# A change to a kernel

A Trainium2 kernel in raw Bass. Each change is traced through the code before it is run; then its result is given, and at the end why.

## The inputs

From the reference program:

~~~python
D_MODEL = 1024
BATCH = 1
SEQ = 512
DEPTH = 2
DEC_BATCH = 8
DEC_SEQ = 8
PAST_LEN = 4096
PAGE_SIZE = 128
D_MIX = D_MODEL
LRU_WIDTH = D_MIX // 4
LRU_BLOCKS = 4
LRU_BLOCK_W = LRU_WIDTH // LRU_BLOCKS
LRU_CONV_W = 4
LRU_C = 8.0
SC_WIDTH = D_MIX // 4
SC_CONV_W = 3
MLA_HEADS = 8
QK_NOPE = 64
QK_ROPE = 32
V_HEAD = (D_MIX - LRU_WIDTH - SC_WIDTH) // MLA_HEADS
Q_LORA = 256
KV_LORA = 128
ROPE_THETA = 10000.0
Q_BLOCK = 128
SM_SCALE = (QK_NOPE + QK_ROPE) ** -0.5
N_IN = 2 * LRU_WIDTH + 3 * SC_WIDTH + Q_LORA + KV_LORA + QK_ROPE
N_GROUPS = 4
EXPERTS_PER_GROUP = 4
N_EXPERTS = N_GROUPS * EXPERTS_PER_GROUP
TOP_K = 2
D_FF_EXPERT = D_MODEL // 4
ALPHA = (2 * DEPTH) ** 0.25
BETA = (8 * DEPTH) ** -0.25
LN_EPS = 1e-5
RMS_EPS = 1e-6
kernel_name = "hymba_rglru_sconv_mla_hmoe_step"
~~~

The reference program's inputs, by name, type and shape:

~~~text
x_prompt: float32 [1, 512, 1024]
x_sample: float32 [8, 8, 1024]
cache_ckv: float32 [2, 320, 128, 128]
cache_krope: float32 [2, 320, 128, 32]
state_lru_h: float32 [2, 8, 256]
state_lru_conv: float32 [2, 8, 3, 256]
state_sconv: float32 [2, 8, 2, 256]
page_table: int32 [8, 32]
w_in: float32 [2, 1024, 1696]
lru_conv_w: float32 [2, 4, 256]
lru_conv_b: float32 [2, 256]
lru_gate_x_w: float32 [2, 4, 64, 64]
lru_gate_x_b: float32 [2, 256]
lru_gate_a_w: float32 [2, 4, 64, 64]
lru_gate_a_b: float32 [2, 256]
lru_lambda: float32 [2, 256]
sc_conv_w: float32 [2, 3, 256]
q_norm_g: float32 [2, 256]
kv_norm_g: float32 [2, 128]
w_uq: float32 [2, 256, 768]
w_uk: float32 [2, 128, 8, 64]
w_uv: float32 [2, 128, 8, 64]
w_out: float32 [2, 1024, 1024]
ln_mix_g: float32 [2, 1024]
ln_mix_b: float32 [2, 1024]
router_group_w: float32 [2, 1024, 4]
router_group_b: float32 [2, 4]
router_expert_w: float32 [2, 1024, 16]
router_expert_b: float32 [2, 16]
w_gate: float32 [2, 16, 1024, 256]
w_up: float32 [2, 16, 1024, 256]
w_down: float32 [2, 16, 256, 1024]
ln_ffn_g: float32 [2, 1024]
ln_ffn_b: float32 [2, 1024]
~~~

## The kernel

This version passes the check below. Parts that the changes do not touch are left out, as marked.

~~~python
from contextlib import ExitStack
import numpy as np
import concourse.bass as bass
from concourse import mybir
F32 = mybir.dt.float32
I32 = mybir.dt.int32
ALU = mybir.AluOpType
ACT = mybir.ActivationFunctionType
AX = mybir.AxisListType.X
P = 128
D = 1024
DEPTH = 2
SEQ = 512
NB = 8
NS = 8
NTOK = SEQ + NB * NS
TILES = 5
HALF = NTOK // 2
KC = D // P
W = 256
NH, NOPE, ROPE, VH = 8, 64, 32, 64
QK = NOPE + ROPE
QL, R = 256, 128
PAST, PAGE = 4096, 128
KEYS_ROW = 8
# ... lines 26 to 28 left out
NE, FF = 16, 256
C = 128
SCALE = QK ** -0.5
# ... lines 32 to 37 stand in the diff
LA = 3 + SEQ + NB * (3 + NS)
LZ = 2 + SEQ + NB * (2 + NS)
LP = 604
# ... lines 41 to 48 stand in the diff
LOADS = [10, 9, 9, 9, 10, 10]
# ... lines 50 to 55 left out
def rows(t):
    return P if t < 4 else NTOK - SEQ
def cols(t):
    return slice(P * t, P * t + rows(t))
# ... lines 60 to 67 left out
    def __init__(self, eng, sem, base=0):
        self.eng, self.sem, self.base, self.n = eng, sem, base, 0
# ... lines 70 to 72 left out
    def settle(self):
        self.eng.wait_ge(self.sem, self.base + self.n)
    def link(self, ins):
        self(ins)
        self.settle()
def build(nc, a, o):
    ctx = ExitStack()
    with ctx:
        def sb(name, shape, dt=F32):
            return ctx.enter_context(nc.sbuf_tensor(name, shape, dt))
        lasting = {}
        for name in ["x_loaded", "table_loaded", "const_loaded", "xs_zeroed", "zero_ready",
                     "dve_start", "layer_end", "layer_go"]:
            lasting[name] = ctx.enter_context(nc.semaphore(name))
        x_loaded, table_loaded, const_loaded = (lasting[n] for n in ["x_loaded", "table_loaded", "const_loaded"])
        xs_zeroed, zero_ready = (lasting[n] for n in ["xs_zeroed", "zero_ready"])
        dve_start, layer_end, layer_go = (lasting[n] for n in ["dve_start", "layer_end", "layer_go"])
# ... lines 90 to 95 stand in the diff
            s = ctx.enter_context(nc.semaphore(name))
            per_layer.append(s)
            return s
        dve_own, act_own = sem("dve_own"), sem("act_own")
        held = sem("held")
        par_loaded, uq_loaded, uk_loaded = sem("par_loaded"), sem("uq_loaded"), sem("uk_loaded")
        gatew_loaded, rout_loaded, kvg_loaded, ln_loaded = sem("gatew_loaded"), sem("rout_loaded"), sem("kvg_loaded"), sem("ln_loaded")
        xt_made, xt_act, xt_dve = sem("xt_made"), sem("xt_act"), sem("xt_dve")
# ... lines 104 to 110 left out
        kn_made, kn_taken, v_made, v_taken, kr_ready = sem("kn_made"), sem("kn_taken"), sem("v_made"), sem("v_taken"), sem("kr_ready")
# ... lines 112 to 118 stand in the diff
        ql_made, ql_taken, qr_ready, q4_loaded = sem("ql_made"), sem("ql_taken"), sem("qr_ready"), sem("q4_loaded")
# ... lines 120 to 126 left out
        olt_made, olt_taken = sem("olt_made"), sem("olt_taken")
# ... lines 128 to 137 stand in the diff
        dn_made, ye_act, ye_dve = sem("dn_made"), sem("ye_act"), sem("ye_dve")
# ... lines 139 to 141 left out
        v_used, out_stored, states_stored = sem("v_used"), sem("out_stored"), sem("states_stored")
# ... lines 143 to 145 left out
        X = sb("X", [P, TILES, D])
        xt_mem = sb("xt_mem", [P, KC * NTOK])
        ring = sb("ring", [P, RING, SLAB])
        catT = sb("catT", [P, KC, NTOK])
# ... lines 150 to 157 left out
        wr = sb("wr", [P, KC, 20])
        par = sb("par", [P, 2, NPAR])
        kvg = sb("kvg", [P, R])
        rbias = sb("rbias", [P, 20])
        const = sb("const", [P, NCONST])
        zero = sb("zero", [P, 256])
        arena = sb("arena", [P, 17800])
        small = sb("small", [P, 64])
        first_row = sb("first_row", [P, 1])
        idx_f = sb("idx_f", [P, NB * CHUNKS])
        idx_i = sb("idx_i", [P, NB * CHUNKS], I32)
        PN = sb("PN", [P, PAIRS * 64])
# ... lines 170 to 175 stand in the diff
        QTp = xt_mem[0:QK, 0:NH * SEQ].rearrange("p (h t) -> p h t", h=NH)
        QTs = xt_mem[0:QK, NH * SEQ:KC * NTOK].rearrange("p (h t) -> p h t", h=NH)
# ... lines 178 to 186 left out
        ident = const[:, C_ID:C_ID + P]
        tri = const[:, C_TRI:C_TRI + P]
        ones = const[:, C_ONE:C_ONE + P]
        mask = const[:, C_MASK:C_MASK + SEQ]
        mask_new = const[:, C_NEW:C_NEW + PAIRS * 64]
# ... lines 192 to 199 stand in the diff
        at = [0]
        def take(n):
            at[0] += n
            assert at[0] <= 17800, at[0]
            return arena[:, at[0] - n:at[0]]
        def v3(ap, k):
            return ap.rearrange("p (a b) -> p a b", a=k)
# ... lines 207 to 227 left out
        kv_at = at[0]
# ... lines 229 to 237 left out
        VV = v3(take(2 * D), 2)
        xe_at = at[0]
        XE = v3(take(2 * D), 2)
        XET = take(2 * D).rearrange("p (b k n) -> p b k n", b=2, k=KC)
        SG = v3(take(2 * 2 * C), 2)
        HT = take(2 * 2 * C).rearrange("p (b k n) -> p b k n", b=2, k=2)
        YE = v3(take(2 * D), 2)
# ... lines 245 to 251 stand in the diff
        MC, RS = small[0:64, 32:33], small[0:64, 33:34]
# ... lines 253 to 259 stand in the diff
        def slot_of(e_half, par_, k):
# ... lines 261 to 285 left out
        def _(sp):
# ... lines 287 to 293 left out
            with sp.Fori(0, DEPTH) as l:
# ... lines 295 to 374 left out
                sp.wait_ge(scattered, l * (16 * 2 * TILES) + 16 * 2 * TILES)
# ... lines 376 to 382 left out
                with sp.Fori(0, 6) as i:
                    moe_step(2 * i + 1, 1)
# ... lines 385 to 390 stand in the diff
# ... lines 391 to 397 left out
                for q in range(2):
                    sp.wait_ge(ye_stored[q], 16 * NE // 2)
# ... lines 400 to 430 left out
        def _(pool):
            pool.memset(zero[:, :], 0.0).then_inc(zero_ready, 1)
            with pool.Fori(0, DEPTH) as l:
                pool.dma_start(table, a["page_table"].partition_broadcast(P)).then_inc(table_loaded, 16)
                def gather(u):
# ... lines 436 to 440 left out
                    pool.indirect_dma_start(out=kv_slot(u), out_offset=None, in_=a["cache"],
                                            in_offset=bass.IndirectOffsetOnAxis(ap=idx_i[:, col:col + 1], axis=0)
# ... lines 443 to 448 left out
# ... lines 449 to 469 stand in the diff
                pool.drain()
                pool.sem_clear(layer_range)
                pool.sem_inc(layer_go, 1)
        @block.scalar
        def _(act):
            with act.Fori(0, DEPTH) as l:
# ... lines 476 to 485 left out
                def xt_copy(n, tiles=range(TILES)):
                    for t in tiles:
                        act.wait_ge(xt_made, 10 * n + 2 * t + 1)
                        act.activation(xT[:, 0:4, cols(t)], v3(PS[:, 4 * n + (2 * t) % 4, :], 4)[:, :, 0:rows(t)], ACT.Copy
                                       ).then_inc(xt_act, 1)
# ... lines 491 to 609 left out
                for n in range(1, HALVES + 1):
# ... lines 611 to 615 left out
                    if n == 1:
                        act.wait_ge(ptn_made, 1)
                        act.activation(PTN, PS[0:64, 7, :], ACT.Copy).then_inc(ptn_taken, 1)
# ... lines 619 to 644 stand in the diff
                def silu(e, q):
                    act.wait_ge(gu_made, e + 1)
                    act.activation(SG[:, q, :], PS[:, 2 + q, 0:2 * C], ACT.Silu).then_inc(silu_ready, 1)
                def ye_copy(e, q, wait_store):
# ... lines 649 to 651 left out
                    act.activation(YE[:, q, 0:512], PS[:, 4 + 2 * q, :], ACT.Copy).then_inc(ye_act, 1)
# ... lines 653 to 670 left out
                with act.If(n_over > 0):
                    with act.Fori(0, n_over) as i:
# ... lines 673 to 675 left out
                        act.activation(SG[:, 0, :], PS[:, 2, 0:2 * C], ACT.Silu).then_inc(ov_act, 1)
                        act.wait_ge(ov_pe, 3 * i + 3)
                        act.wait_ge(ye_stored[0], 16 * NE // 2)
                        act.activation(YE[:, 0, 0:512], PS[:, 4, :], ACT.Copy).then_inc(ov_act, 1)
                norms(1)
                act.drain()
                act.sem_inc(layer_end, 1)
                act.wait_ge(layer_go, l + 1)
        @block.vector
        def _(dve):
# ... lines 686 to 694 stand in the diff
                own = Own(dve, dve_own)
                def xt_copy(n, tiles=range(TILES)):
                    for t in tiles:
                        dve.wait_ge(xt_made, 10 * n + 2 * t + 2)
                        dve.tensor_copy(xT[:, 4:8, cols(t)], v3(PS[:, 4 * n + (2 * t + 1) % 4, :], 4)[:, :, 0:rows(t)]
                                        ).then_inc(xt_dve, 1)
# ... lines 701 to 932 left out
                for q in range(2):
# ... lines 934 to 1074 stand in the diff
                def h_mul(e, q):
                    dve.wait_ge(silu_ready, e + 1)
                    dve.tensor_tensor(HT[:, q, :, :], v3(SG[:, q, :], 2), v3(PS[:, 2 + q, 2 * C:4 * C], 2), ALU.mult).then_inc(h_ready, 1)
# ... lines 1078 to 1100 left out
                with dve.If(n_over > 0):
                    with dve.Fori(0, n_over) as i:
# ... lines 1103 to 1105 left out
                        dve.tensor_tensor(HT[:, 0, :, :], v3(SG[:, 0, :], 2), v3(PS[:, 2, 2 * C:4 * C], 2), ALU.mult).then_inc(ov_dve, 1)
                        dve.wait_ge(ov_pe, 3 * i + 3)
# ... lines 1108 to 1129 stand in the diff
        @block.tensor
        def _(pe):
# ... lines 1132 to 1150 stand in the diff
# ... lines 1151 to 1389 left out
                def values():
# ... lines 1391 to 1393 left out
                    ins.then_inc(yc_made, 1)
# ... lines 1395 to 1446 stand in the diff
                        for i in range(4):
                            ins = pe.transpose(PS[:, half, P * i:P * i + C], src[:, 4 * half + i::KC], ident)
                        if ins_sem is xet_made or half == 1:
# ... lines 1450 to 1524 left out
def _constants():
# ... lines 1526 to 1534 left out
    pos = np.concatenate([np.arange(SEQ), PAST + np.arange(NB * NS) % NS, np.zeros(64)]).astype(np.float32)
    freqs = np.float32(10000.0) ** (-np.arange(16, dtype=np.float32) / np.float32(16))
    ang = pos[:, None] * freqs[None, :]
    both = np.concatenate([np.cos(ang), np.sin(ang)], 1).reshape(TILES, P, 32)
# ... lines 1539 to 1547 stand in the diff
# ... lines 1548 to 1592 left out
    for k, shape in _OUTS:
# ... lines 1594 to 1597 left out
~~~

## The check

Each version is built for the chip and then run in the instruction-level simulator with its race detector on. The run must end, and the outputs must be finite and agree with the reference within bounds. A version can fail by a data race, a semaphore race, a deadlock, NaN or inf, wrong values, a read of memory that it has not written, or a refusal by the build. The simulator fills memory that was never written with NaN and refuses most reads of bytes that still belong to an earlier tile.

## Change 1, to the kernel above

~~~diff
--- before.py
+++ after.py
@@ -32,6 +32,8 @@
 ALPHA = (2 * DEPTH) ** 0.25
 LN_EPS, RMS_EPS = 1e-5, 1e-6
 MORE = (NTOK - 1) // C
+ORDER = [0, 1, 2, 4, 3]
+EARLY = 3
 OVER = 2 * NTOK // (C + 1)
 SLOTS = (NE + OVER) * C
 NEG = -1e30
@@ -41,8 +43,8 @@
 P_CW, P_CB, P_GXB, P_GAB, P_LAM, P_SW, P_QG, P_H0, P_CS, P_SS = 0, 4, 5, 6, 7, 8, 11, 12, 20, 44
 NPAR = 60
 ST_H, ST_C, ST_S, NST = 0, 9, 36, 54
-C_ID, C_TRI, C_ONE, C_MASK, C_NEW, C_CS, C_SEL, C_P16, C_VAL, C_PRI, C_EC, C_GAP, C_IOTA, NCONST = np.cumsum(
-    [0, 128, 128, 128, 512, 256, 160, 8, 1, 5, 4, 16, 16, 16]).tolist()
+C_ID, C_TRI, C_ONE, C_MASK, C_NEW, C_CS, C_SEL, C_P16, C_LIM, C_PRI, C_EC, C_GAP, C_IOTA, NCONST = np.cumsum(
+    [0, 128, 128, 128, 512, 256, 160, 8, 1, 4, 16, 16, 16, 16]).tolist()
 RING = 6
 SLAB = KC * W
 FIRST_E = 12
@@ -90,6 +92,7 @@
         ring_loaded = [ctx.enter_context(nc.semaphore(f"ring_loaded{i}")) for i in range(RING)]
         kv_loaded = [ctx.enter_context(nc.semaphore(f"kv_loaded{i}")) for i in range(KVS)]
         scattered = ctx.enter_context(nc.semaphore("scattered"))
+        scattered2 = ctx.enter_context(nc.semaphore("scattered2"))
         g_loaded = [ctx.enter_context(nc.semaphore(f"g_loaded{i}")) for i in range(4)]
         per_layer = []
         def sem(name):
@@ -112,7 +115,6 @@
         loga_ready, expa_ready, mult2_ready, mult_ready = sem("loga_ready"), sem("expa_ready"), sem("mult2_ready"), sem("mult_ready")
         lam_exp, lam_ln = sem("lam_exp"), sem("lam_ln")
         st_ready, st_made, st_taken = sem("st_ready"), sem("st_made"), sem("st_taken")
-        mixed_ab = sem("mixed_ab")
         s_made, s_taken, nm_ready, p_ready = sem("s_made"), sem("s_taken"), sem("nm_ready"), sem("p_ready")
         pt_made, pt_taken, pv_made, o_ready, ot_made, ot_taken = (
             sem("pt_made"), sem("pt_taken"), sem("pv_made"), sem("o_ready"), sem("ot_made"), sem("ot_taken"))
@@ -128,10 +130,9 @@
         yc_made, yc_act, yc_dve = sem("yc_made"), sem("yc_act"), sem("yc_dve")
         y_made, y_taken = sem("y_made"), sem("y_taken")
         var_ready, std_ready, x_ready = sem("var_ready"), sem("std_ready"), sem("x_ready")
-        rt_made, lg_ready, re_ready, le_ready, ree_ready = (
-            sem("rt_made"), sem("lg_ready"), sem("re_ready"), sem("le_ready"), sem("ree_ready"))
-        m_ready, pos_made, slots_ready = sem("m_ready"), sem("pos_made"), sem("slots_ready")
-        ax_ready = sem("ax_ready")
+        x1_made, x1_taken = sem("x1_made"), sem("x1_taken")
+        rt_made, lg_ready, re_ready = sem("rt_made"), sem("lg_ready"), sem("re_ready")
+        m_ready, pos_made, early_ready, slots_ready = sem("m_ready"), sem("pos_made"), sem("early_ready"), sem("slots_ready")
         xe_loaded = [sem("xe_loaded0"), sem("xe_loaded1")]
         xet_made, xet_act, xet_dve = sem("xet_made"), sem("xet_act"), sem("xet_dve")
         gu_made, silu_ready, h_ready = sem("gu_made"), sem("silu_ready"), sem("h_ready")
@@ -170,6 +171,8 @@
         stat = sb("stat", [P, 48])
         w12 = sb("w12", [P, 2, TILES])
         slot_i = sb("slot_i", [P, 2, TILES], I32)
+        slot_a = sb("slot_a", [P, 2, EARLY], I32)
+        slot_b = sb("slot_b", [P, 2, EARLY], I32)
         over_i = sb("over_i", [1, 1 + OVER], I32)
         PS = ctx.enter_context(nc.psum_tensor("PS", [P, 8, 512], F32))
         xT = xt_mem[:, :].rearrange("p (c t) -> p c t", c=KC)
@@ -192,8 +195,8 @@
         cs = const[:, C_CS:C_CS + 160].rearrange("p (t n) -> p t n", t=TILES)
         sel = const[:, C_SEL:C_SEL + PAGES_CH]
         p16 = const[:, C_P16:C_P16 + 1]
-        valid = const[:, C_VAL:C_VAL + TILES]
-        pri = const[:, C_PRI:C_PRI + 4]
+        limits = const[:, C_LIM:C_LIM + MORE]
+        pri = const[:, C_PRI:C_PRI + NE]
         first_slot = const[:, C_EC:C_EC + NE]
         gap = const[:, C_GAP:C_GAP + NE]
         iota = const[0:1, C_IOTA:C_IOTA + OVER]
@@ -245,7 +248,23 @@
         g_at = at[0]
         take(4 * D)
         G = [v3(arena[:, at_:at_ + 2 * D], 2) for at_ in (g_at, g_at + 2 * D, xe_at, xe_at + 2 * D)]
-        rt = take(1200)
+        rt_at = [g_at]
+        def r_take(n):
+            rt_at[0] += n
+            assert rt_at[0] <= kv_at, rt_at[0]
+            return arena[:, rt_at[0] - n:rt_at[0]]
+        def r5(n):
+            return v3(r_take(TILES * n), TILES)
+        GE, EL, EQ, POSF, DG = r5(4), r5(NE), r5(NE), r5(NE), r5(5)
+        MM = r_take(3 * TILES * NE).rearrange("p (k t e) -> p k t e", k=3, t=TILES)
+        GEA = v3(r_take(EARLY * NE), EARLY)
+        PICK = r_take(2 * TILES * NE)
+        SC = v3(r_take(8 * TILES), 8)
+        SL = v3(r_take(2 * TILES), 2)
+        OTC = v3(r_take(NE * MORE), NE)
+        OT, INC, OB, CUM = r_take(NE + 1), r_take(NE + 1), r_take(NE), r_take(NE)
+        OVF = r_take(1 + OVER)[0:1, :]
+        OVT = PICK[0:1, 0:OVER * NE].rearrange("p (i e) -> p i e", i=OVER)
         SSQ, RST = small[:, 0:10], small[:, 10:20]
         sp8, lam_t = small[:, 20:22], small[:, 22:26]
         MX, NM = small[:, 26:29], small[:, 29:32]
@@ -253,7 +272,7 @@
         BN = sb("BN", [P, 2, 16])
         LSUM = sb("LSUM", [P, 4, NH])
         RL = sb("RL", [P, 4, NH])
-        eps = sb("eps", [P, 2])
+        eps = sb("eps", [P, 3])
         HS = sb("HS", [P, 2, NB])
         xs = nc.dram_tensor("xs", (SLOTS, D), F32, kind="Internal").ap()
         ys = nc.dram_tensor("ys", (SLOTS, D), F32, kind="Internal").ap()
@@ -385,6 +404,8 @@
                     moe_step(2 * i + 2, 0)
                 moe_step(13, 1)
                 moe_step(14, 0, load_x=False, load_gu=False)
+                sp.wait_ge(scattered2, l * (16 * 2 * EARLY) + 16 * 2 * EARLY)
+                sp.sem_inc(held, 1)
                 n_over = sp.value_load(over_i[0:1, 0:1], min_val=0, max_val=OVER)
                 def next_slabs(early, ns):
                     with sp.If((n_over < 1) if early else (n_over > 0)):
@@ -449,21 +470,33 @@
                 pool.wait_ge(states_stored, 1)
                 for u in range(KVS_RING, KV_USES):
                     gather(u)
+                def scatter(idx, p, k, signal, **limit):
+                    t = ORDER[p]
+                    pool.indirect_dma_start(out=xs, out_offset=bass.IndirectOffsetOnAxis(ap=idx[0:rows(t), k, p:p + 1], axis=0),
+                                            in_=X[0:rows(t), t, :], in_offset=None, **limit).then_inc(signal, 16)
+                pool.wait_ge(early_ready, 1)
+                pool.wait_ge(xs_zeroed, 32)
+                pool.wait_ge(x_ready, EARLY)
+                for p in range(EARLY):
+                    for k in range(2):
+                        scatter(slot_a, p, k, scattered, bounds_check=SLOTS - 1, oob_is_err=False)
                 pool.wait_ge(slots_ready, 1)
-                pool.wait_ge(xs_zeroed, 32)
                 pool.wait_ge(x_ready, TILES)
-                for t in range(TILES):
+                for p in range(EARLY, TILES):
                     for k in range(2):
-                        pool.indirect_dma_start(out=xs, out_offset=bass.IndirectOffsetOnAxis(ap=slot_i[0:rows(t), k, t:t + 1], axis=0),
-                                                in_=X[0:rows(t), t, :], in_offset=None).then_inc(scattered, 16)
+                        scatter(slot_i, p, k, scattered)
+                pool.wait_ge(slots_ready, 2)
+                for p in range(EARLY):
+                    for k in range(2):
+                        scatter(slot_b, p, k, scattered2, bounds_check=SLOTS - 1, oob_is_err=False)
                 pool.wait_ge(ov_done, 1)
-                for t in range(TILES):
-                    if t >= 4:
-                        pool.wait_ge(v_used, t - 3)
+                for p, t in enumerate(ORDER):
+                    if p >= 4:
+                        pool.wait_ge(v_used, p - 3)
                     for k in range(2):
-                        pool.indirect_dma_start(out=G[t % 4][0:rows(t), k, :], out_offset=None, in_=ys,
-                                                in_offset=bass.IndirectOffsetOnAxis(ap=slot_i[0:rows(t), k, t:t + 1], axis=0)
-                                                ).then_inc(g_loaded[t % 4], 16)
+                        pool.indirect_dma_start(out=G[p % 4][0:rows(t), k, :], out_offset=None, in_=ys,
+                                                in_offset=bass.IndirectOffsetOnAxis(ap=slot_i[0:rows(t), k, p:p + 1], axis=0)
+                                                ).then_inc(g_loaded[p % 4], 16)
                 pool.wait_ge(x_ready, 2 * TILES)
                 pool.wait_ge(layer_end, l * 4 + 4)
                 pool.sem_inc(held, 1)
@@ -619,26 +652,32 @@
                     if n % 2 == 1:
                         weights(n // 2)
                         o0_copy(n - 1)
-                def norms(n, tiles=range(TILES)):
-                    for t in tiles:
-                        r = rows(t)
-                        act.wait_ge(var_ready, n * TILES + t + 1)
-                        act.activation(BN[0:r, t % 2, 14:15], BN[0:r, t % 2, 13:14], ACT.Sqrt, bias=eps[0:r, 1:2]
+                def norms(n, places=range(TILES)):
+                    for p in places:
+                        r = rows(ORDER[p])
+                        act.wait_ge(var_ready, n * TILES + p + 1)
+                        act.activation(BN[0:r, p % 2, 14:15], BN[0:r, p % 2, 13:14], ACT.Sqrt, bias=eps[0:r, 1 + n:2 + n]
                                        ).then_inc(std_ready, 1)
+                def x1_copy(p):
+                    t = ORDER[p]
+                    for half in range(2):
+                        act.wait_ge(x1_made, 2 * p + half + 1)
+                        act.activation(xT[:, 4 * half:4 * half + 4, cols(t)], v3(PS[:, 4 + 2 * (p % 2) + half, :], 4)[:, :, 0:rows(t)], ACT.Copy
+                                       ).then_inc(x1_taken, 1)
                 norms(0, [0])
                 act.wait_ge(yc_made, 1)
                 act.activation(catT[0:64, 4:8, SEQ:NTOK], v3(PS[0:64, 5, 0:256], 4), ACT.Copy).then_inc(yc_act, 1)
-                norms(0, range(1, 4))
-                xt_copy(1, range(4))
+                norms(0, [1])
+                x1_copy(0)
+                x1_copy(1)
+                norms(0, [2])
+                x1_copy(2)
+                norms(0, [3])
+                x1_copy(3)
                 norms(0, [4])
-                xt_copy(1, [4])
+                x1_copy(4)
                 act.wait_ge(lg_ready, 1)
-                act.activation(rt[:, 100:120], rt[:, 100:120], ACT.Exp).then_inc(re_ready, 1)
-                act.wait_ge(le_ready, 1)
-                act.activation(rt[:, 240:260], rt[:, 240:260], ACT.Exp).then_inc(ree_ready, 1)
-                act.wait_ge(scattered, l * (16 * 2 * TILES) + 16 * 2 * TILES)
-                act.activation(X[:, 0:4, :], X[:, 0:4, :], ACT.Copy, scale=ALPHA)
-                act.activation(X[0:64, 4, :], X[0:64, 4, :], ACT.Copy, scale=ALPHA).then_inc(ax_ready, 1)
+                act.activation(DG, DG, ACT.Exp).then_inc(re_ready, 1)
                 def xet_copy(e, q):
                     act.wait_ge(xet_made, 2 * e + 1)
                     act.activation(XET[:, q, 0:4, :], v3(PS[:, 0, :], 4), ACT.Copy).then_inc(xet_act, 1)
@@ -686,9 +725,10 @@
             dve.memset(PT[64:P, 4, :], 0.0).then_inc(dve_start, 1)
             dve.memset(eps[:, 0:1], RMS_EPS).then_inc(dve_start, 1)
             dve.memset(eps[:, 1:2], LN_EPS).then_inc(dve_start, 1)
+            dve.memset(eps[:, 2:3], LN_EPS / ALPHA ** 2).then_inc(dve_start, 1)
             dve.memset(small[:, :], 1.0).then_inc(dve_start, 1)
             dve.memset(first_row[:, :], 0.0).then_inc(dve_start, 1)
-            dve.wait_ge(dve_start, 5)
+            dve.wait_ge(dve_start, 6)
             dve.wait_ge(const_loaded, 16)
             layer_rows = float(a["cache"].shape[0] // DEPTH)
             with dve.Fori(0, DEPTH) as l:
@@ -934,141 +974,138 @@
                     dve.tensor_copy(OLT.rearrange("p h (j q s) -> p j q h s", j=NB // 2, q=2)[:, :, q],
                                     PS[:, 4, :].rearrange("p (j q h s) -> p j q h s", j=NB // 2, q=2, h=NH)[:, :, q]
                                     ).then_inc(olt_taken, 1)
-                def stats(n, t):
-                    r, v, bn = rows(t), VV[0:rows(t), t % 2, :], BN[0:rows(t), t % 2, :]
+                def stats(p):
+                    r = rows(ORDER[p])
+                    v, bn = VV[0:r, p % 2, :], BN[0:r, p % 2, :]
                     own(dve.bn_stats(bn[:, 0:6], v[:, 0:512]))
                     own.link(dve.bn_stats(bn[:, 6:12], v[:, 512:1024]))
                     dve.bn_aggr(bn[:, 12:14], bn[:, 0:12]).then_inc(var_ready, 1)
-                def inverse(n, t):
-                    bn = BN[0:rows(t), t % 2, :]
-                    dve.wait_ge(std_ready, n * TILES + t + 1)
+                def inverse(n, p):
+                    bn = BN[0:rows(ORDER[p]), p % 2, :]
+                    dve.wait_ge(std_ready, n * TILES + p + 1)
                     own(dve.reciprocal(bn[:, 15:16], bn[:, 14:15]))
-                def gain(n, t):
-                    r, v, bn = rows(t), VV[0:rows(t), t % 2, :], BN[0:rows(t), t % 2, :]
+                def gain(p):
+                    t = ORDER[p]
+                    r = rows(t)
+                    v, bn = VV[0:r, p % 2, :], BN[0:r, p % 2, :]
                     own.link(dve.scalar_tensor_tensor(out=v, in0=v, scalar=bn[:, 12:13], in1=ln_rows[0:r, 0, :], op0=ALU.subtract, op1=ALU.mult))
                     dve.scalar_tensor_tensor(out=X[0:r, t, :], in0=v, scalar=bn[:, 15:16], in1=ln_rows[0:r, 1, :], op0=ALU.mult, op1=ALU.add
                                              ).then_inc(x_ready, 1)
-                def residual(t):
-                    r, b = rows(t), 2 * (t % 2)
-                    dve.wait_ge(y_made, t + 1)
-                    if t >= 2:
-                        dve.wait_ge(x_ready, t - 1)
+                def residual(p):
+                    t = ORDER[p]
+                    r = rows(t)
+                    dve.wait_ge(y_made, p + 1)
+                    if p >= 2:
+                        dve.wait_ge(x_ready, p - 1)
                     if t == 4:
                         for q in range(2):
-                            ins = dve.scalar_tensor_tensor(out=VV[0:64, 0, 512 * q:512 * q + 512], in0=X[0:64, 4, 512 * q:512 * q + 512], scalar=ALPHA,
-                                                           in1=PS[64 * q:64 * q + 64, q, :], op0=ALU.mult, op1=ALU.add)
+                            ins = dve.scalar_tensor_tensor(out=VV[0:64, p % 2, 512 * q:512 * q + 512], in0=X[0:64, 4, 512 * q:512 * q + 512], scalar=ALPHA,
+                                                           in1=PS[64 * q:64 * q + 64, 2, :], op0=ALU.mult, op1=ALU.add)
                         ins.then_inc(y_taken, 1)
-                        dve.wait_ge(y_taken, t + 1)
-                        stats(0, t)
-                        return
-                    dve.scalar_tensor_tensor(out=VV[0:r, t % 2, :], in0=X[0:r, t, :], scalar=ALPHA,
-                                             in1=PS[0:r, b:b + 2, :].rearrange("p a b -> p (a b)"),
-                                             op0=ALU.mult, op1=ALU.add).then_inc(y_taken, 1)
-                    dve.wait_ge(y_taken, t + 1)
-                    stats(0, t)
+                    else:
+                        b = 2 * (t % 2) if p < EARLY else 0
+                        dve.scalar_tensor_tensor(out=VV[0:r, p % 2, :], in0=X[0:r, t, :], scalar=ALPHA,
+                                                 in1=PS[0:r, b:b + 2, :].rearrange("p a b -> p (a b)"),
+                                                 op0=ALU.mult, op1=ALU.add).then_inc(y_taken, 1)
+                    dve.wait_ge(y_taken, p + 1)
+                    stats(p)
                 dve.wait_ge(ln_loaded, 16)
-                for t in range(4):
-                    residual(t)
-                    if t >= 1:
-                        gain(0, t - 1)
-                    if t == 1:
-                        dve.wait_ge(yc_made, 1)
-                        dve.tensor_copy(catT[64:P, 4:8, SEQ:NTOK], v3(PS[0:64, 6, 0:256], 4)).then_inc(yc_dve, 1)
-                    inverse(0, t)
-                gain(0, 3)
-                xt_copy(1, [0, 1])
-                residual(4)
-                xt_copy(1, [2, 3])
-                inverse(0, 4)
-                gain(0, 4)
-                xt_copy(1, [4])
-                def r5(lo, *dims):
-                    n = int(np.prod(dims))
-                    ap = rt[:, lo:lo + TILES * n].rearrange("p (t n) -> p t n", t=TILES)
-                    return ap if len(dims) == 1 else ap.rearrange("p t (g e) -> p t g e", g=dims[0])
-                LG = r5(0, 20)
-                GE, EE = r5(100, 4), r5(240, 4)
-                G1, E1, E2 = r5(120, 4), r5(260, 4), r5(280, 4)
-                TMP, PR = r5(140, 16), r5(220, 4)
-                sc5 = rt[:, 300:380].rearrange("p (k t) -> p k t", k=16)
-                MM = rt[:, 400:640].rearrange("p (k t e) -> p k t e", k=3, t=TILES)
-                CUM = rt[:, 640:640 + 96].rearrange("p (t e) -> p t e", t=TILES + 1)
-                SL = r5(740, 16)
-                NE_, OT, INC, OB = (rt[:, 820 + 16 * k:836 + 16 * k] for k in range(4))
-                T2 = r5(890, 16)
-                OVT = rt[0:1, 980:980 + OVER * NE].rearrange("p (i e) -> p i e", i=OVER)
-                OVF = rt[0:1, 1120:1120 + 1 + OVER]
-                def bc(ap, n):
-                    return ap.unsqueeze(2).to_broadcast([P, TILES, n])
-                def first_of(dst, val, top):
-                    own.link(dve.tensor_tensor(dst, val, bc(top, 4), ALU.is_equal))
-                    own.link(dve.tensor_tensor(PR, dst, pri.unsqueeze(1).to_broadcast([P, TILES, 4]), ALU.mult))
-                    own.link(dve.tensor_reduce(sc5[:, 15, :], PR, AX, ALU.max))
-                    own.link(dve.tensor_tensor(dst, PR, bc(sc5[:, 15, :], 4), ALU.is_equal))
+                own(dve.memset(OT[:, 0:1], 0.0))
+                def norm_mix(p):
+                    residual(p)
+                    inverse(0, p)
+                    gain(p)
+                norm_mix(0)
+                norm_mix(1)
+                dve.wait_ge(yc_made, 1)
+                dve.tensor_copy(catT[64:P, 4:8, SEQ:NTOK], v3(PS[0:64, 6, 0:256], 4)).then_inc(yc_dve, 1)
+                norm_mix(2)
+                norm_mix(3)
+                def over16(ap, n):
+                    return ap.unsqueeze(2).to_broadcast([P, n, NE])
+                def each(ap, n):
+                    return ap.unsqueeze(1).to_broadcast([P, n, ap.shape[1]])
+                def route(p0, p1):
+                    n = p1 - p0
+                    lg = v3(PS[:, 3, 32 * p0:32 * p1], n)
+                    lg_g, lg_e = lg[:, :, 0:4], lg[:, :, 4:20].rearrange("p t (g e) -> p t g e", g=4)
+                    ge, el, eq = GE[:, p0:p1, :], EL[:, p0:p1, :], EQ[:, p0:p1, :]
+                    g_max, g_top, m1, t1, m2, t2 = (SC[:, k, p0:p1] for k in range(6))
+                    own.link(dve.tensor_reduce(g_max, lg_g, AX, ALU.max))
+                    own.link(dve.tensor_tensor(ge, lg_g, g_max.unsqueeze(2).to_broadcast([P, n, 4]), ALU.is_equal))
+                    own.link(dve.tensor_tensor(ge, ge, each(pri[:, 0:4], n), ALU.mult))
+                    own.link(dve.tensor_reduce(g_top, ge, AX, ALU.max))
+                    own.link(dve.tensor_tensor(ge, ge, g_top.unsqueeze(2).to_broadcast([P, n, 4]), ALU.subtract))
+                    own.link(dve.scalar_tensor_tensor(out=el.rearrange("p t (g e) -> p t g e", g=4), in0=ge.unsqueeze(3).to_broadcast([P, n, 4, 4]),
+                                                      scalar=-NEG, in1=lg_e, op0=ALU.mult, op1=ALU.add))
+                    for k, (m, top) in enumerate([(m1, t1), (m2, t2)]):
+                        mm = MM[:, k, p0:p1, :]
+                        own.link(dve.tensor_reduce(m, el, AX, ALU.max))
+                        own.link(dve.tensor_tensor(eq, el, over16(m, n), ALU.is_equal))
+                        own.link(dve.tensor_tensor(eq, eq, each(pri, n), ALU.mult))
+                        own.link(dve.tensor_reduce(top, eq, AX, ALU.max))
+                        own.link(dve.tensor_tensor(mm, eq, over16(top, n), ALU.is_equal))
+                        if k == 0:
+                            own.link(dve.scalar_tensor_tensor(out=el, in0=mm, scalar=NEG, in1=el, op0=ALU.mult, op1=ALU.add))
+                    dve.tensor_tensor(MM[:, 2, p0:p1, :], MM[:, 0, p0:p1, :], MM[:, 1, p0:p1, :], ALU.add).then_inc(m_ready, 1)
+                    own(dve.tensor_tensor(DG[:, p0:p1, 0:4], lg_g, g_max.unsqueeze(2).to_broadcast([P, n, 4]), ALU.subtract))
+                    own(dve.tensor_tensor(DG[:, p0:p1, 4], m2, m1, ALU.subtract))
+                def pick(dst, places, p0, p1):
+                    n = p1 - p0
+                    both = PICK[:, 0:2 * n * NE].rearrange("p (k t e) -> p k t e", k=2, t=n)
+                    own.link(dve.tensor_tensor(both, MM[:, 0:2, p0:p1, :], places.unsqueeze(1).to_broadcast([P, 2, n, NE]), ALU.mult))
+                    own.link(dve.tensor_reduce(SL[:, :, p0:p1], both, AX, ALU.add))
+                    return dve.tensor_copy(dst, SL[:, :, p0:p1])
                 dve.wait_ge(rt_made, 1)
-                dve.wait_ge(rout_loaded, 32)
-                own.link(dve.memset(LG[:, 4, :], 0.0))
-                own(dve.tensor_tensor(LG[:, 0:4, :], v3(PS[:, 2, 0:128], 4)[:, :, 0:20],
-                                      rbias[:, :].unsqueeze(1).to_broadcast([P, 4, 20]), ALU.add))
-                own.link(dve.tensor_tensor(LG[0:64, 4, :], PS[0:64, 2, 128:148], rbias[0:64, :], ALU.add))
-                own.link(dve.tensor_reduce(sc5[:, 0, :], LG[:, :, 0:4], AX, ALU.max))
-                dve.tensor_tensor(GE, LG[:, :, 0:4], bc(sc5[:, 0, :], 4), ALU.subtract).then_inc(lg_ready, 1)
-                dve.wait_ge(re_ready, 1)
-                own(dve.tensor_reduce(sc5[:, 1, :], GE, AX, ALU.add))
-                own.link(dve.tensor_reduce(sc5[:, 2, :], GE, AX, ALU.max))
-                own.link(dve.reciprocal(sc5[:, 3, :], sc5[:, 1, :]))
-                own.link(dve.tensor_tensor(sc5[:, 3, :], sc5[:, 3, :], sc5[:, 2, :], ALU.mult))
-                first_of(G1, GE, sc5[:, 2, :])
-                el = LG[:, :, 4:20].rearrange("p t (g e) -> p t g e", g=4)
-                t4 = TMP.rearrange("p t (g e) -> p t g e", g=4)
-                own.link(dve.tensor_tensor(t4, el, G1.unsqueeze(3).to_broadcast([P, TILES, 4, 4]), ALU.mult))
-                own.link(dve.tensor_reduce(EE, t4.rearrange("p t g e -> p t e g"), AX, ALU.add))
-                own.link(dve.tensor_reduce(sc5[:, 4, :], EE, AX, ALU.max))
-                dve.tensor_tensor(EE, EE, bc(sc5[:, 4, :], 4), ALU.subtract).then_inc(le_ready, 1)
-                dve.wait_ge(ree_ready, 1)
-                own.link(dve.tensor_reduce(sc5[:, 5, :], EE, AX, ALU.max))
-                first_of(E1, EE, sc5[:, 5, :])
-                own.link(dve.scalar_tensor_tensor(out=EE, in0=E1, scalar=-2.0, in1=EE, op0=ALU.mult, op1=ALU.add))
-                own.link(dve.tensor_reduce(sc5[:, 6, :], EE, AX, ALU.max))
-                first_of(E2, EE, sc5[:, 6, :])
-                own.link(dve.tensor_tensor(G1, G1, bc(valid, 4), ALU.mult))
-                g4 = G1.unsqueeze(3).to_broadcast([P, TILES, 4, 4])
-                for k, e in enumerate([E1, E2]):
-                    own.link(dve.tensor_tensor(MM[:, k, :, :].rearrange("p t (g e) -> p t g e", g=4), g4,
-                                               e.unsqueeze(2).to_broadcast([P, TILES, 4, 4]), ALU.mult))
-                own(dve.memset(CUM[:, 0, :], 0.0))
-                own.link(dve.tensor_tensor(MM[:, 2, :, :], MM[:, 0, :, :], MM[:, 1, :, :], ALU.add))
-                for t in range(TILES):
-                    own.link(dve.tensor_tensor(CUM[:, t + 1, :], CUM[:, t, :], MM[:, 2, t, :], ALU.add))
-                dve.sem_inc(m_ready, 1)
-                own.link(dve.tensor_tensor(sc5[:, 7, :], sc5[:, 5, :], sc5[:, 6, :], ALU.add))
-                own.link(dve.reciprocal(sc5[:, 7, :], sc5[:, 7, :]))
-                own.link(dve.tensor_tensor(sc5[:, 7, :], sc5[:, 7, :], sc5[:, 3, :], ALU.mult))
-                own(dve.tensor_tensor(w12[:, 0, :], sc5[:, 5, :], sc5[:, 7, :], ALU.mult))
-                own(dve.tensor_tensor(w12[:, 1, :], sc5[:, 6, :], sc5[:, 7, :], ALU.mult))
+                route(0, EARLY)
+                dve.wait_ge(m_ready, 1)
+                own.link(dve.tensor_tensor(CUM, MM[:, 2, 0, :], MM[:, 2, 1, :], ALU.add))
+                own(dve.tensor_tensor(CUM, CUM, MM[:, 2, 2, :], ALU.add))
+                posf, eq = POSF[:, 0:EARLY, :], EQ[:, 0:EARLY, :]
+                pos = v3(PS[:, 2, 0:EARLY * NE], EARLY)
                 dve.wait_ge(pos_made, 1)
-                POS = v3(PS[:, 3, 0:TILES * NE], TILES)
-                own.link(dve.tensor_copy(NE_, PS[:, 3, 256:256 + NE]))
-                own.link(dve.tensor_scalar(OT, NE_, float(C), None, ALU.is_gt))
-                for k in range(2, MORE + 1):
-                    own.link(dve.scalar_tensor_tensor(out=OT, in0=NE_, scalar=float(C * k), in1=OT, op0=ALU.is_gt, op1=ALU.add))
-                own.link(dve.tensor_tensor_scan(INC, ones[:, 0:NE], OT, 0.0, ALU.mult, ALU.add))
-                own.link(dve.tensor_tensor(OB, INC, OT, ALU.subtract))
-                own.link(dve.scalar_tensor_tensor(out=OB, in0=OB, scalar=float(C), in1=gap, op0=ALU.mult, op1=ALU.add))
-                own.link(dve.tensor_scalar(T2, POS, float(C), None, ALU.is_ge))
-                own.link(dve.tensor_tensor(T2, T2, OB.unsqueeze(1).to_broadcast([P, TILES, NE]), ALU.mult))
-                own.link(dve.tensor_tensor(SL, POS, first_slot.unsqueeze(1).to_broadcast([P, TILES, NE]), ALU.add))
-                own.link(dve.tensor_tensor(SL, SL, T2, ALU.add))
-                for k in range(2):
-                    own.link(dve.tensor_tensor(T2, SL, MM[:, k, :, :], ALU.mult))
-                    own.link(dve.tensor_reduce(sc5[:, 8 + k, :], T2, AX, ALU.add))
-                dve.tensor_copy(slot_i[:, :, :], sc5[:, 8:10, :]).then_inc(slots_ready, 1)
-                own.link(dve.tensor_tensor(OVT, INC[0:1, :].unsqueeze(1).to_broadcast([1, OVER, NE]),
+                own(dve.tensor_tensor(posf, pos, each(first_slot, EARLY), ALU.add))
+                own.link(dve.tensor_scalar(GEA, pos, float(C), None, ALU.is_ge))
+                own.link(dve.scalar_tensor_tensor(out=eq, in0=GEA, scalar=1e6, in1=posf, op0=ALU.mult, op1=ALU.add))
+                pick(slot_a[:, :, :], eq, 0, EARLY).then_inc(early_ready, 1)
+                norm_mix(4)
+                dve.wait_ge(rt_made, 2)
+                route(EARLY, TILES)
+                own.settle()
+                dve.sem_inc(lg_ready, 1)
+                n = TILES - EARLY
+                posf, eq = POSF[:, EARLY:TILES, :], EQ[:, EARLY:TILES, :]
+                pos = v3(PS[:, 2, 64:64 + n * NE], n)
+                dve.wait_ge(pos_made, 2)
+                own(dve.tensor_tensor(posf, pos, each(first_slot, n), ALU.add))
+                own.link(dve.tensor_tensor(OTC, PS[:, 2, 128:128 + NE].unsqueeze(2).to_broadcast([P, NE, MORE]), each(limits, NE), ALU.is_gt))
+                own.link(dve.tensor_reduce(OT[:, 1:NE + 1], OTC, AX, ALU.add))
+                own.link(dve.tensor_tensor_scan(INC, ones[:, 0:NE + 1], OT, 0.0, ALU.mult, ALU.add))
+                own.link(dve.scalar_tensor_tensor(out=OB, in0=INC[:, 0:NE], scalar=float(C), in1=gap, op0=ALU.mult, op1=ALU.add))
+                own.link(dve.scalar_tensor_tensor(out=eq, in0=pos, scalar=float(C), in1=each(OB, n), op0=ALU.is_ge, op1=ALU.mult))
+                own.link(dve.tensor_tensor(posf, posf, eq, ALU.add))
+                pick(slot_i[:, :, EARLY:TILES], posf, EARLY, TILES).then_inc(slots_ready, 1)
+                posf, eq = POSF[:, 0:EARLY, :], EQ[:, 0:EARLY, :]
+                own.link(dve.tensor_tensor(eq, GEA, each(OB, EARLY), ALU.mult))
+                own.link(dve.tensor_tensor(posf, posf, eq, ALU.add))
+                own(pick(slot_i[:, :, 0:EARLY], posf, 0, EARLY))
+                own.link(dve.tensor_scalar(GEA, GEA, -1e6, 1e6, ALU.mult, ALU.add))
+                own.link(dve.tensor_tensor(posf, posf, GEA, ALU.add))
+                own(pick(slot_b[:, :, :], posf, 0, EARLY))
+                own.settle()
+                own.link(dve.tensor_tensor(OVT, INC[0:1, 1:NE + 1].unsqueeze(1).to_broadcast([1, OVER, NE]),
                                            iota.unsqueeze(2).to_broadcast([1, OVER, NE]), ALU.is_le))
                 own.link(dve.tensor_reduce(OVF[:, 1:1 + OVER], OVT, AX, ALU.add))
                 own.link(dve.tensor_scalar(OVF[:, 1:1 + OVER], OVF[:, 1:1 + OVER], float(NE - 1), None, ALU.min))
-                own.link(dve.tensor_copy(OVF[:, 0:1], INC[0:1, NE - 1:NE]))
+                own.link(dve.tensor_copy(OVF[:, 0:1], INC[0:1, NE:NE + 1]))
                 dve.tensor_copy(over_i[:, :], OVF).then_inc(slots_ready, 1)
+                dve.wait_ge(re_ready, 1)
+                g_sum, w_all = SC[:, 6, :], SC[:, 7, :]
+                own.link(dve.tensor_reduce(g_sum, DG[:, :, 0:4], AX, ALU.add))
+                own.link(dve.scalar_tensor_tensor(out=w_all, in0=DG[:, :, 4], scalar=1.0, in1=g_sum, op0=ALU.add, op1=ALU.mult))
+                own.link(dve.tensor_scalar(w_all, w_all, ALPHA, None, ALU.mult))
+                own.link(dve.reciprocal(w12[:, 0, :], w_all))
+                own.link(dve.tensor_tensor(w12[:, 1, :], w12[:, 0, :], DG[:, :, 4], ALU.mult))
                 def xet_copy(e, q):
                     dve.wait_ge(xet_made, 2 * e + 2)
                     dve.tensor_copy(XET[:, q, 4:8, :], v3(PS[:, 1, :], 4)).then_inc(xet_dve, 1)
@@ -1108,22 +1145,21 @@
                         dve.wait_ge(ye_stored[0], 16 * NE // 2)
                         dve.tensor_copy(YE[:, 0, 512:1024], PS[:, 5, :]).then_inc(ov_dve, 1)
                 dve.wait_ge(ln_loaded, 32)
-                dve.wait_ge(ax_ready, 1)
-                for t in range(TILES):
-                    r, q = rows(t), t % 2
-                    if t >= 2:
-                        dve.wait_ge(x_ready, TILES + t - 1)
-                    dve.wait_ge(g_loaded[t % 4], l * (64 if t % 4 == 0 else 32) + (64 if t == 4 else 32))
-                    own.link(dve.scalar_tensor_tensor(out=VV[0:r, q, :], in0=G[t % 4][0:r, 0, :], scalar=w12[0:r, 0, t:t + 1],
+                for p, t in enumerate(ORDER):
+                    r, q = rows(t), p % 2
+                    if p >= 2:
+                        dve.wait_ge(x_ready, TILES + p - 1)
+                    dve.wait_ge(g_loaded[p % 4], l * (64 if p % 4 == 0 else 32) + (64 if p == 4 else 32))
+                    own.link(dve.scalar_tensor_tensor(out=VV[0:r, q, :], in0=G[p % 4][0:r, 0, :], scalar=w12[0:r, 0, p:p + 1],
                                                       in1=X[0:r, t, :], op0=ALU.mult, op1=ALU.add))
-                    dve.scalar_tensor_tensor(out=VV[0:r, q, :], in0=G[t % 4][0:r, 1, :], scalar=w12[0:r, 1, t:t + 1],
+                    dve.scalar_tensor_tensor(out=VV[0:r, q, :], in0=G[p % 4][0:r, 1, :], scalar=w12[0:r, 1, p:p + 1],
                                              in1=VV[0:r, q, :], op0=ALU.mult, op1=ALU.add).then_inc(v_used, 1)
-                    dve.wait_ge(v_used, t + 1)
-                    stats(1, t)
-                    if t >= 1:
-                        gain(1, t - 1)
-                    inverse(1, t)
-                gain(1, TILES - 1)
+                    dve.wait_ge(v_used, p + 1)
+                    stats(p)
+                    if p >= 1:
+                        gain(p - 1)
+                    inverse(1, p)
+                gain(TILES - 1)
                 dve.drain()
                 dve.sem_inc(layer_end, 1)
                 dve.wait_ge(layer_go, l + 1)
@@ -1132,19 +1168,27 @@
             pe.wait_ge(const_loaded, 16)
             pe.wait_ge(x_loaded, 32)
             with pe.Fori(0, DEPTH) as l:
-                def turn_x(n, tiles=range(TILES)):
-                    for t in tiles:
+                def turn_x():
+                    for t in range(TILES):
                         r = rows(t)
-                        if n == 1:
-                            pe.wait_ge(x_ready, t + 1)
                         for half in range(2):
                             k = 2 * t + half
                             if k >= 4:
-                                pe.wait_ge((xt_act, xt_dve)[half], TILES * n + (k - 4) // 2 + 1)
+                                pe.wait_ge((xt_act, xt_dve)[half], (k - 4) // 2 + 1)
                             for i in range(4):
-                                ins = pe.transpose(PS[:, 4 * n + k % 4, P * i:P * i + r], X[0:r, t, 4 * half + i::KC], ident[0:r, 0:r])
+                                ins = pe.transpose(PS[:, k % 4, P * i:P * i + r], X[0:r, t, 4 * half + i::KC], ident[0:r, 0:r])
                             ins.then_inc(xt_made, 1)
-                turn_x(0)
+                def turn_x1(p):
+                    t = ORDER[p]
+                    r = rows(t)
+                    pe.wait_ge(x_ready, p + 1)
+                    if p >= 2:
+                        pe.wait_ge(x1_taken, 2 * p - 2)
+                    for half in range(2):
+                        for i in range(4):
+                            ins = pe.transpose(PS[:, 4 + 2 * (p % 2) + half, P * i:P * i + r], X[0:r, t, 4 * half + i::KC], ident[0:r, 0:r])
+                        ins.then_inc(x1_made, 1)
+                turn_x()
                 pe.wait_ge(xt_act, TILES)
                 pe.wait_ge(xt_dve, TILES)
                 pe.wait_ge(ring_loaded[0], loaded(l, 0, 0))
@@ -1395,52 +1439,75 @@
                 for s in range(4, 6):
                     pe.wait_ge(ring_loaded[s], loaded(l, s, 1))
                 pe.wait_ge(wo_loaded, 32)
-                def mix_out(t):
-                    if t >= 2:
-                        pe.wait_ge(y_taken, t - 1)
+                def mix_out(p, quarters=range(4)):
+                    t = ORDER[p]
+                    if p >= 2:
+                        pe.wait_ge(y_taken, p - 1)
                     if t == 4:
                         for n in range(2):
                             for c in range(KC):
                                 for q in range(2):
-                                    ins = pe.matmul(PS[64 * q:64 * q + 64, q, 256 * n:256 * n + 256], catT[:, c, cols(t)],
+                                    ins = pe.matmul(PS[64 * q:64 * q + 64, 2, 256 * n:256 * n + 256], catT[:, c, cols(t)],
                                                     v3(w_outs[2 * q + n], KC)[:, c, :], start=(c == 0), stop=(c == KC - 1))
                         ins.then_inc(y_made, 1)
                         return
-                    for n in range(4):
+                    b = 2 * (t % 2) if p < EARLY else 0
+                    for n in quarters:
                         for c in range(KC):
-                            ins = pe.matmul(PS[0:rows(t), 2 * (t % 2) + n // 2, 256 * (n % 2):256 * (n % 2) + 256], catT[:, c, cols(t)],
+                            ins = pe.matmul(PS[0:rows(t), b + n // 2, 256 * (n % 2):256 * (n % 2) + 256], catT[:, c, cols(t)],
                                             v3(w_outs[n], KC)[:, c, :], start=(c == 0), stop=(c == KC - 1))
-                    ins.then_inc(y_made, 1)
-                def logits(t):
-                    pe.wait_ge(xt_act, TILES + t + 1)
-                    pe.wait_ge(xt_dve, TILES + t + 1)
+                    if n == 3:
+                        ins.then_inc(y_made, 1)
+                def logits(p):
+                    t = ORDER[p]
+                    pe.wait_ge(x1_taken, 2 * p + 2)
+                    lg = PS[:, 3, 32 * p:32 * p + 20]
+                    pe.matmul(lg[0:rows(t), :], ones[0:1, 0:rows(t)], rbias[0:1, :], start=True, stop=False)
                     for c in range(KC):
-                        ins = pe.matmul(PS[0:rows(t), 2, 32 * t:32 * t + 20], xT[:, c, cols(t)], wr[:, c, :], start=(c == 0), stop=(c == KC - 1))
+                        ins = pe.matmul(lg[0:rows(t), :], xT[:, c, cols(t)], wr[:, c, :], start=False, stop=(c == KC - 1))
+                    return ins
+                def places(p0, p1, at_):
+                    n = p1 - p0
+                    out = PS[:, 2, at_:at_ + n * NE]
+                    pe.matmul(out, tri, MM[:, 2, p0:p1, :], start=True, stop=True, skip_group_check=True)
+                    for p in range(p0, p1 - 1):
+                        r, m = rows(ORDER[p]), p1 - 1 - p
+                        ins = pe.matmul(v3(out[:, (p + 1 - p0) * NE:], m), ones[0:r, :], MM[0:r, 2, p, :].unsqueeze(1).to_broadcast([r, m, NE]),
+                                        start=False, stop=True, skip_group_check=True)
                     return ins
                 mix_out(0)
                 turn_ol()
                 mix_out(1)
                 values()
                 mix_out(2)
-                mix_out(3)
                 pe.wait_ge(yc_act, 1)
                 pe.wait_ge(yc_dve, 1)
-                turn_x(1, [0, 1])
-                mix_out(4)
-                turn_x(1, [2, 3])
+                turn_x1(0)
+                turn_x1(1)
+                mix_out(3)
+                turn_x1(2)
                 pe.wait_ge(rout_loaded, 32)
-                pe.wait_ge(y_taken, TILES)
-                for t in range(4):
-                    logits(t)
-                turn_x(1, [4])
-                ins = logits(4)
+                for p in range(EARLY):
+                    ins = logits(p)
                 ins.then_inc(rt_made, 1)
+                mix_out(4, [0, 1])
                 pe.wait_ge(m_ready, 1)
-                MM2 = rt[:, 400 + 2 * TILES * NE:400 + 3 * TILES * NE]
-                pe.matmul(PS[:, 3, 0:TILES * NE], tri, MM2, start=True, stop=False)
-                pe.matmul(PS[:, 3, 0:TILES * NE], ones, rt[:, 640:640 + TILES * NE], start=False, stop=True)
-                pe.matmul(PS[:, 3, 256:256 + NE], ones, rt[:, 640 + TILES * NE:640 + (TILES + 1) * NE], start=True, stop=True
-                          ).then_inc(pos_made, 1)
+                pe.wait_ge(y_taken, 4)
+                places(0, EARLY, 0).then_inc(pos_made, 1)
+                mix_out(4, [2, 3])
+                turn_x1(3)
+                pe.wait_ge(early_ready, 1)
+                logits(3)
+                turn_x1(4)
+                logits(4).then_inc(rt_made, 1)
+                pe.wait_ge(m_ready, 2)
+                places(EARLY, TILES, 64)
+                pe.matmul(PS[:, 2, 64:64 + 2 * NE].rearrange("p (t e) -> p t e", t=2), ones, CUM.unsqueeze(1).to_broadcast([P, 2, NE]),
+                          start=False, stop=True, skip_group_check=True)
+                count = PS[:, 2, 128:128 + NE]
+                pe.matmul(count, ones, CUM, start=True, stop=False)
+                pe.matmul(count, ones[0:64, :], MM[0:64, 2, 3, :], start=False, stop=False)
+                pe.matmul(count, ones, MM[:, 2, 4, :], start=False, stop=True).then_inc(pos_made, 1)
                 pe.wait_ge(slots_ready, 2)
                 def turn_e(src, ins_sem):
                     for half in range(2):
@@ -1539,9 +1606,9 @@
     c[:, C_CS:C_CS + 160] = both.transpose(1, 0, 2).reshape(P, 160)
     c[:, C_SEL:C_SEL + PAGES_CH] = p[:, None] // ROWS_PAGE == np.arange(PAGES_CH)[None]
     c[:, C_P16] = p % ROWS_PAGE
-    c[:, C_VAL:C_VAL + 5] = (np.arange(5)[None] * P + p[:, None]) < NTOK
-    c[:, C_PRI:C_PRI + 4] = [4, 3, 2, 1]
+    c[:, C_LIM:C_LIM + MORE] = C * np.arange(1, MORE + 1)
     e = np.arange(NE)
+    c[:, C_PRI:C_PRI + NE] = NE - e
     c[:, C_EC:C_EC + NE] = e * C
     c[:, C_GAP:C_GAP + NE] = (NE - 1) * C - e * C
     c[:, C_IOTA:C_IOTA + NE] = e
~~~

### Trace

1. Inventory, in diff order.
 - `ORDER=[0,1,2,4,3]`, `EARLY=3`.
 - Constants: `C_VAL` becomes `C_LIM` (4 wide), `C_PRI` grows to 16.
 - Semaphores: new `scattered2`, `x1_made`, `x1_taken`, `early_ready`; `mixed_ab`, `le_ready`, `ree_ready`, `ax_ready` go.
 - New SBUF `slot_a`, `slot_b`; `eps` grows to 3 columns.
 - Router scratch moves from its own 1200 words into the start of the G area.
 - SP waits `scattered2` before `n_over`.
 - Pool scatters in three parts and gathers by place.
 - ACT makes all second-transpose copies, one Exp, and no ALPHA scaling.
 - DVE: new norm order, `route` twice, `pick` four times.
 - PE: `turn_x1` on banks 4-7, logits in bank 3, places in bank 2, t=4 output in bank 2.

2. Constant table. The offsets run P16 at 1320, LIM 1321, PRI 1325, EC 1341, GAP 1357, IOTA 1373, NCONST 1389: 14 names and 14 numbers. `MORE` = 575//128 = 4 matches LIM; `OVER` = 1152//129 = 8 fits iota. Closed.

3. Scratch placement. GE 20, EL/EQ/POSF 240, DG 25, MM 240, GEA 48, PICK 160, SC 40, SL 10, OTC 64, OT 17, INC 17, OB 16, CUM 16, OVF 9: 922 words from `g_at`, and the assertion keeps them below `kv_at`. Does a gather into G[0] land on live scratch? Gathers follow `pool.wait_ge(ov_done, 1)`, after all experts, and DVE forms `w12` before its expert work. OVT needs 128 of PICK's 160. What attention temporary lay under OT at its early memset is in omitted lines; nothing printed shows a late reader.

4. PSUM banks 0-3. Places 0,1,2 use 0/1, 2/3, 0/1; place 3 (t=4) uses bank 2; place 4 uses 0/1. `mix_out(3)` waits `y_taken` 2, so bank 2 and 3 of place 1 are read out; `mix_out(4,...)` waits 3, freeing 0/1. Logits go to bank 3 after `mix_out(3)`. `places(0,EARLY,0)` follows `pe.wait_ge(y_taken, 4)`, so place 3's bank 2 is read. DVE reads bank 3 in `route`, including the DG operations; `logits(3)` waits `early_ready`, and the links in `pick` settle DG first. Closed.

5. The t=4 groups now share bank 2 in partitions 0-63 and 64-127, interleaved over q. Does one start clear the other's bits? The Trainium skill (PSUM page) has zero regions per bank and quadrant, and q=0 and q=1 hold different quadrants. The second n starts only after the first n's columns are complete. Closed.

6. Banks 4-7. `turn_x1(0)` takes 4,5, `turn_x1(1)` 6,7. Before them PE waits `yc_act` and `yc_dve`, so the reads of 5 and 6 are done. Places 2,3,4 wait `x1_taken` 2,4,6, which is exactly the copies of place p-2. Logits wait 2p+2, up to 10. Closed.

7. Deadlock trial. ACT: norm 0, yc copy, norm 1, copies 0 and 1, norm 2, copy 2, norm 3, copy 3, norm 4, copy 4. DVE norm 1 needs ACT norm 1, which needs `yc_made`; PE reaches `values` after `mix_out(1)` without a DVE normalization. Place 2's transpose needs x_ready 3, supplied by norm 2. `rt_made` 1 needs copy 2, before norm 3 on ACT; norm 3 needs y_made 4, already issued. PE waits `m_ready` 1, DVE gives it after norm 3 and rt_made 1. DVE waits `pos_made` 1, given before the second half of place 4; `y_made` 5 follows; DVE reaches it after `early_ready`. `turn_x1(4)` needs x_ready 5. No cycle.

8. Route arithmetic. The top group gets offset 0, others -1e30 or lower. The first pick is pushed down by 1e30; m2 is then the second within the group. With Exp, g_max gives 1, so weight 1 is 1/(g_sum(1+e2)), divided by ALPHA; `eps` at LN_EPS/ALPHA² makes the unscaled norm equal. `eps[:, 2:3]` is written at the start and `dve_start` 6 counts it.

9. Rows 64-127 of place 3. `lg` reads columns 96-115 of bank 3 in all partitions, but logits write 64 rows. Those bytes hold place 1's full 128-row product, finite. MM there is garbage, yet `ones[0:r,:]` and `ones[0:64, :]` exclude it, and only 64 rows are scattered. In the tri matmul it must reach only rows above 63, true for a count of earlier rows; `tri` is built in omitted lines. The differences stay at or below 0, so Exp is bounded.

10. Positions. First group: tri start over 48 columns, then place 0 to columns 16-47 and place 1 to 32-47. Second: columns 64-95, place 3 to 80-95, CUM to both. The count starts at column 128 when the others are finished. CUM's second add is settled by later links before `m_ready` 2. Counts agree: 3 places plus 64 plus 128 rows.

11. Slots. `slot_a` adds 1e6 where pos>=128, beyond 3071, so skipped; `slot_b` adds 1e6 to the others. All early rows are written once. OT has a leading zero, so INC[0:16] is the exclusive sum and INC[16] the total. SL reuse: the slot_a copy is followed by early_ready, PE's wait, rt_made 2 and DVE's wait; later copies are settled through `own`. Closed.

12. Scatter counts: 6+4 = 10 DMAs, 160 per layer; `scattered2` 96 per layer, matching both waits. `slot_b` waits `slots_ready` 2, after `own.settle()`. Does the third scatter race SP's expert loads from xs? Its real rows are at 2048 and above, those loads below; overflow loads follow SP's `scattered2` wait. X is overwritten by DVE only after gathers behind `ov_done`; SP's wait precedes its later work.

13. Operand form: the `scalar_tensor_tensor` building `el` has three free dimensions, but ge and el are contiguous and lg_e collapses to [n,16]; the Trainium skill does not state a limit for this instruction. One PSUM input only. K=1 bias matmul is a plain shape. `rout_loaded` precedes it.

14. Removed waits: DVE's rbias read moved to PE, whose wait covers it. BN and VV reuse is held by x_ready p-1 in both norms. g_loaded counts by p: 64 for slot 0, 32 otherwise. The output store's waits are in omitted lines; whether they count tiles in the old order is not printed.

15. Forecast: no printed line leads to failure. The riskiest new access is the `slot_b` scatter into xs beside expert loads, closed by disjoint rows and the `scattered2` wait. A pass is expected, with residual doubt over that access's tracking and the operand form.

Verdict before the run: it passes the check (chance of passing: 70 in 100).

### Result

The version passed the check. It also gave the right result on a Trainium2 chip.

## Why change 1 passed

A near version failed with a data race:

~~~text
PsumBankConflict: PSUM bank conflict (core 0): DVE READ(PS) and the earlier PE WRITE(PS) both use PSUM bank 3, partitions 0-31, and nothing orders them: the earlier instruction is PE instruction #1509 and engine DVE is only synchronized with PE instructions through #1486.
Prior Instruction I-4346 :  PE Matmult out=[dt.float32@PS_set+1600:[[4096, 128], [1, 20]]] in=[dt.float32@wr_set+60:[[160, 128], [1, 20]], dt.float32@xt_mem_set+1984:[[4608, 128], [1, 128]]] start_tensor_calc=False stop_tensor_calc=False tile_size=(128, 128) tile_position=(0, 0) 
[cut]
~~~

From that version to this one:

~~~diff
--- before.py
+++ after.py
@@ -1057,4 +1057,5 @@
                     own.link(dve.tensor_reduce(SL[:, :, p0:p1], both, AX, ALU.add))
                     return dve.tensor_copy(dst, SL[:, :, p0:p1])
+                dve.wait_ge(rt_made, 1)
                 route(0, EARLY)
                 dve.wait_ge(m_ready, 1)
@@ -1071,6 +1072,6 @@
                 dve.wait_ge(rt_made, 2)
                 route(EARLY, TILES)
+                own.settle()
                 dve.sem_inc(lg_ready, 1)
-                own.settle()
                 n = TILES - EARLY
                 posf, eq = POSF[:, EARLY:TILES, :], EQ[:, EARLY:TILES, :]
@@ -1496,4 +1497,5 @@
                 mix_out(4, [2, 3])
                 turn_x1(3)
+                pe.wait_ge(early_ready, 1)
                 logits(3)
                 turn_x1(4)
~~~

The change most easily breaks where `route(0, EARLY)` reads router logits from PSUM bank 3 while PE may still be accumulating them. `dve.wait_ge(rt_made, 1)` closes this: PE increments `rt_made` on the last matmul of `logits(2)`.

The near version lacked that wait. Its message names a PE write at `PS_set+1600`, which is 1536+64: bank 3, column 64, the columns of place 2. The weight offset 60 is 3×20 and the `xt_mem` offset 1984 is 3×576+256, so it is the `c=3` matmul of `logits(2)`.

DVE was ordered only through #1486. From there to #1509 is 23 instructions, 9+9+5: two whole `logits` calls, then the bias matmul and four chunks. So #1486 is likely the last transpose of `turn_x1(2)`, known to DVE through ACT's copy and `std_ready`. The DVE reader is likely the first `tensor_reduce` in `route`; the message does not name it.

The deciding rule is in the message and on the skill's PSUM page: two engines must not use one bank and quadrant unordered. Removing the wait was not run on a chip.

The trace in hindsight. The forecast was right. Step 4 covers the bank-3 risk by ordering `logits(3)` after the reads of `route`, but never names the wait that holds the first `route` behind `logits(2)`. Only step 7 mentions it, with "DVE gives it after norm 3 and rt_made 1", as part of the deadlock check, so the likeliest race was closed in passing.

Steps 3 and 12 rest on the left-out signaller of `ov_done`, step 9 on the left-out construction of `tri`, and step 14 leaves the output store's waits open. The pass settles the doubts in step 13 over the operand form, in step 14 over the store and in step 15 over the tracking of `xs`, for the inputs run; the correct result on a chip supports the same.

To carry over. When one engine reads a PSUM bank that PE fills with several matmul groups, check that a wait of the reader covers the last group it reads, directly or through another engine, since an earlier wait may cover only instructions before those groups.
